# Reordering of the weight-stream and side-work schedule for a layer (the ORDER table), with new GpSimd cost constants in the planner

A Trainium2 kernel in Tile, reviewed for correctness before it was run.

## The reference

~~~python
import math
import jax, jax.numpy as jnp
from jax import lax
import numpy as np
D_MODEL = 1024
BATCH = 1
SEQ = 256
DEPTH = 2
N_META = 16
CHUNK = 128
PAD = CHUNK
ROPE_THETA = 10000.0
EPS = 1e-6
LB_FLOOR = 1e-30
RET_HEADS = 4
RET_DK = 128
RET_DV = 256
HG_HEADS = 8
HG_DK = 128
HG_DV = 128
DA_HEADS = 8
DA_DH = 64
DA_DV = 2 * DA_DH
N_BRANCH = 3
BRANCH_WIDTH = 1024
D_FF = 2816
CONV_W = 3
Q_BLOCK = 128
MASK_VALUE = -1e30
RET_QK_W = RET_HEADS * RET_DK
RET_V_W = RET_HEADS * RET_DV
HG_K_W = HG_HEADS * HG_DK
HG_V_W = HG_HEADS * HG_DV
DA_QK_W = DA_HEADS * 2 * DA_DH
DA_V_W = DA_HEADS * DA_DV
IN_SPLITS = (RET_QK_W, RET_QK_W, RET_V_W, RET_V_W, HG_K_W, HG_K_W, HG_V_W, HG_V_W, DA_QK_W, DA_QK_W, DA_V_W, N_BRANCH * D_MODEL)
IN_WIDTH = sum(IN_SPLITS)
F32 = jnp.float32
kernel_name = 'hybrid_retention_hgrn2_diffattn_block'
def _rms(x):
    xf = x.astype(F32)
    return xf * lax.rsqrt(jnp.mean(xf * xf, axis=-1, keepdims=True) + EPS)
def rms_norm(x, g):
    return (_rms(x) * g.astype(F32)).astype(x.dtype)
def rope(x, pos):
    d = x.shape[-1]
    inv = ROPE_THETA ** (-jnp.arange(0, d, 2, dtype=F32) / d)
    ang = pos.astype(F32)[:, None] * inv[None, :]
    cos = jnp.cos(ang)[None, :, None, :]
    sin = jnp.sin(ang)[None, :, None, :]
    x1, x2 = jnp.split(x, 2, axis=-1)
    return jnp.concatenate([x1 * cos - x2 * sin, x2 * cos + x1 * sin], axis=-1)
def to_chunks(x):
    b, l = x.shape[:2]
    return jnp.swapaxes(x.reshape((b, l // CHUNK, CHUNK) + x.shape[2:]), 0, 1)
def from_chunks(x):
    n, b = x.shape[:2]
    return jnp.swapaxes(x, 0, 1).reshape((b, n * CHUNK) + x.shape[3:])
def retention(q, k, v, gate, valid, pos):
    b = q.shape[0]
    q = rope(q, pos)
    k = jnp.where(valid[None, :, None, None], rope(k, pos) * RET_DK ** -0.5, 0.0)
    log_g = jnp.log1p(-jnp.exp2(-5.0 - jnp.arange(RET_HEADS, dtype=F32)))
    idx = jnp.arange(CHUNK, dtype=F32)
    gap = idx[:, None] - idx[None, :]
    intra = jnp.where(gap >= 0, jnp.exp(log_g[:, None, None] * jnp.maximum(gap, 0.0)), 0.0)
    q_dec = jnp.exp(log_g[:, None] * (idx[None, :] + 1.0))
    k_dec = jnp.exp(log_g[:, None] * (CHUNK - 1.0 - idx[None, :]))
    c_dec = jnp.exp(log_g * CHUNK)[None, :, None, None]
    def step(state, xs):
        qc, kc, vc = xs
        s = jnp.einsum('bqhd,bkhd->bhqk', qc, kc) * intra[None]
        o = jnp.einsum('bhqk,bkhe->bqhe', s, vc) + jnp.einsum('bqhd,hq,bhde->bqhe', qc, q_dec, state)
        state = c_dec * state + jnp.einsum('bkhd,hk,bkhe->bhde', kc, k_dec, vc)
        return state, o
    s0 = jnp.zeros((b, RET_HEADS, RET_DK, RET_DV), F32)
    _, o = lax.scan(step, s0, (to_chunks(q), to_chunks(k), to_chunks(v)))
    o = _rms(from_chunks(o)) * jax.nn.silu(gate)
    return o.reshape(b, -1, RET_V_W)
def hgrn2(q, f_logit, inp, gate, lb, valid):
    b = q.shape[0]
    lbh = lb.reshape(HG_HEADS, HG_DK)
    log_f = jnp.logaddexp(jnp.log(jnp.maximum(lbh, LB_FLOOR)), jnp.log1p(-lbh) + jax.nn.log_sigmoid(f_logit))
    k = (1.0 - lbh) * jax.nn.sigmoid(-f_logit)
    v = jnp.where(valid[None, :, None, None], inp, 0.0)
    causal = jnp.tril(jnp.ones((CHUNK, CHUNK), bool))[None, :, :, None, None]
    def step(state, xs):
        qc, kc, vc, lfc = xs
        cb = jnp.cumsum(lfc, axis=1)
        rel = cb[:, :, None] - cb[:, None, :]
        dec = jnp.where(causal, jnp.exp(jnp.where(causal, rel, 0.0)), 0.0)
        a = jnp.einsum('bqhd,bkhd,bqkhd->bhqk', qc, kc, dec)
        o = jnp.einsum('bhqk,bkhe->bqhe', a, vc) + jnp.einsum('bqhd,bhde->bqhe', qc * jnp.exp(cb), state)
        c_end = cb[:, -1]
        state = jnp.exp(c_end)[..., None] * state + jnp.einsum('bkhd,bkhe->bhde', kc * jnp.exp(c_end[:, None] - cb), vc)
        return state, o
    s0 = jnp.zeros((b, HG_HEADS, HG_DK, HG_DV), F32)
    _, o = lax.scan(step, s0, (to_chunks(q), to_chunks(k), to_chunks(v), to_chunks(log_f)))
    o = _rms(from_chunks(o)) * jax.nn.silu(gate)
    return o.reshape(b, -1, HG_V_W)
def diff_attention(q, k, v, lam_p, subln_g, lambda_init, valid, pos):
    b, l = q.shape[:2]
    lp = lam_p.astype(F32)
    lam = jnp.exp(jnp.sum(lp[0] * lp[1])) - jnp.exp(jnp.sum(lp[2] * lp[3])) + lambda_init
    q = rope(q.reshape(b, l, 2 * DA_HEADS, DA_DH), pos).reshape(b, l, DA_HEADS, 2, DA_DH) * DA_DH ** -0.5
    k = rope(k.reshape(b, l, 2 * DA_HEADS, DA_DH), pos).reshape(b, l, DA_HEADS, 2, DA_DH)
    n_blk = l // Q_BLOCK
    q_blocks = jnp.swapaxes(q.reshape(b, n_blk, Q_BLOCK, DA_HEADS, 2, DA_DH), 0, 1)
    key_pos = jnp.arange(l)
    def block(args):
        qb, bi = args
        s = jnp.einsum('bqhmd,bkhmd->bhmqk', qb, k)
        q_pos = bi * Q_BLOCK + jnp.arange(Q_BLOCK)
        allowed = (key_pos[None, :] <= q_pos[:, None]) & valid[None, :]
        p = jax.nn.softmax(jnp.where(allowed, s, MASK_VALUE), axis=-1)
        w = p[:, :, 0] - lam * p[:, :, 1]
        return jnp.einsum('bhqk,bkhe->bqhe', w, v)
    o = lax.map(block, (q_blocks, jnp.arange(n_blk)))
    o = jnp.swapaxes(o, 0, 1).reshape(b, l, DA_HEADS, DA_DV)
    o = _rms(o) * subln_g.astype(F32) * (1.0 - lambda_init)
    return o.reshape(b, l, DA_V_W)
def mixer(hn, w_in, w_branch, w_out, lb, lam_p, subln_g, lambda_init, valid, pos):
    b, l, _ = hn.shape
    proj = (hn @ w_in).astype(F32)
    offs = [int(o) for o in np.cumsum(IN_SPLITS)[:-1]]
    rq, rk, rv, rg, hq, hf, hi, hg, dq, dk, dv, mg = jnp.split(proj, offs, axis=-1)
    o_ret = retention(rq.reshape(b, l, RET_HEADS, RET_DK), rk.reshape(b, l, RET_HEADS, RET_DK),
                      rv.reshape(b, l, RET_HEADS, RET_DV), rg.reshape(b, l, RET_HEADS, RET_DV), valid, pos)
    o_hg = hgrn2(hq.reshape(b, l, HG_HEADS, HG_DK), hf.reshape(b, l, HG_HEADS, HG_DK),
                 hi.reshape(b, l, HG_HEADS, HG_DV), hg.reshape(b, l, HG_HEADS, HG_DV), lb, valid)
    o_da = diff_attention(dq.reshape(b, l, DA_HEADS, 2, DA_DH), dk.reshape(b, l, DA_HEADS, 2, DA_DH),
                          dv.reshape(b, l, DA_HEADS, DA_DV), lam_p, subln_g, lambda_init, valid, pos)
    branches = jnp.stack([o_ret, o_hg, o_da], axis=2)
    y_b = jnp.einsum('blnc,ncd->blnd', branches, w_branch.astype(F32))
    gates = jax.nn.sigmoid(mg.reshape(b, l, N_BRANCH, D_MODEL))
    y = jnp.sum(gates * y_b, axis=2)
    return y.astype(hn.dtype) @ w_out
def conv_ffn(hn, w_ffn_in, conv_w, conv_b, w_ffn_out, valid):
    l = hn.shape[1]
    u = jnp.where(valid[None, :, None], hn @ w_ffn_in, 0.0)
    up = jnp.pad(u, ((0, 0), (CONV_W - 1, 0), (0, 0)))
    c = conv_b + sum(conv_w[j] * up[:, j:j + l] for j in range(CONV_W))
    gate, val = jnp.split(c, 2, axis=-1)
    return (jax.nn.silu(gate) * val) @ w_ffn_out
def setup_inputs(seed: int = 0) -> dict:
    key = jax.random.key(seed)
    ks = jax.random.split(key, 16)
    def nrm(k, shape, scale):
        return jax.random.normal(k, shape, F32) * scale
    return {
        'x': nrm(ks[0], (BATCH, SEQ, D_MODEL), 1.0),
        'meta': nrm(ks[1], (N_META, D_MODEL), 1.0),
        'norm_mix_g': 1.0 + nrm(ks[2], (DEPTH, D_MODEL), 0.02),
        'w_in': nrm(ks[3], (DEPTH, D_MODEL, IN_WIDTH), D_MODEL ** -0.5),
        'w_branch': nrm(ks[4], (DEPTH, N_BRANCH, BRANCH_WIDTH, D_MODEL), BRANCH_WIDTH ** -0.5),
        'w_out': nrm(ks[5], (DEPTH, D_MODEL, D_MODEL), D_MODEL ** -0.5),
        'hg_lb': nrm(ks[6], (DEPTH, HG_K_W), 0.1),
        'da_lambda': nrm(ks[7], (DEPTH, 4, DA_DH), 0.1),
        'da_subln_g': 1.0 + nrm(ks[8], (DEPTH, DA_DV), 0.02),
        'norm_ffn_g': 1.0 + nrm(ks[9], (DEPTH, D_MODEL), 0.02),
        'w_ffn_in': nrm(ks[10], (DEPTH, D_MODEL, 2 * D_FF), D_MODEL ** -0.5),
        'ffn_conv_w': nrm(ks[11], (DEPTH, CONV_W, 2 * D_FF), CONV_W ** -0.5),
        'ffn_conv_b': nrm(ks[12], (DEPTH, 2 * D_FF), 0.01),
        'w_ffn_out': nrm(ks[13], (DEPTH, D_FF, D_MODEL), D_FF ** -0.5),
        'norm_final_g': 1.0 + nrm(ks[14], (D_MODEL,), 0.02),
    }
def reference(x, meta, norm_mix_g, w_in, w_branch, w_out, hg_lb, da_lambda, da_subln_g,
              norm_ffn_g, w_ffn_in, ffn_conv_w, ffn_conv_b, w_ffn_out, norm_final_g):
    b, s, d = x.shape
    l = PAD + s
    h = jnp.concatenate([jnp.zeros((b, PAD - N_META, d), x.dtype),
                         jnp.broadcast_to(meta[None].astype(x.dtype), (b, N_META, d)), x], axis=1)
    t = jnp.arange(l)
    valid = t >= PAD - N_META
    pos = t - (PAD - N_META)
    lb_soft = jax.nn.softmax(hg_lb.astype(F32), axis=0)
    lbs = jnp.cumsum(lb_soft, axis=0) - lb_soft[0]
    for li in range(DEPTH):
        lambda_init = 0.8 - 0.6 * math.exp(-0.3 * li)
        h = h + mixer(rms_norm(h, norm_mix_g[li]), w_in[li], w_branch[li], w_out[li], lbs[li],
                      da_lambda[li], da_subln_g[li], lambda_init, valid, pos)
        h = h + conv_ffn(rms_norm(h, norm_ffn_g[li]), w_ffn_in[li], ffn_conv_w[li], ffn_conv_b[li],
                         w_ffn_out[li], valid)
    h = rms_norm(h, norm_final_g)
    return h[:, PAD:]
_drawn_inputs = setup_inputs
def setup_inputs(seed=0):
    import zlib
    import numpy as np
    out = dict(_drawn_inputs(seed))
    spreads = {}
    factors = {'da_subln_g': 4.753,
     'norm_ffn_g': 2.723,
     'ffn_conv_b': 5.683,
     'norm_final_g': 8.311,
     'hg_lb': 8.0}
    for name, (base, spread) in spreads.items():
        noise = np.random.default_rng([zlib.crc32(name.encode()), seed]).standard_normal(out[name].shape)
        drawn = base * np.exp(spread * noise) if base else spread * noise
        out[name] = __import__('jax').numpy.asarray(drawn.astype(out[name].dtype))
    for name, factor in factors.items():
        out[name] = (out[name] * factor).astype(out[name].dtype)
    return out
~~~

## The kernel before

This version passed the check below.

Parts that the change does not touch are left out, as marked.

~~~python
import bisect
import heapq
import math
from contextlib import ExitStack
import numpy as np
import concourse.bass as bass
import concourse.tile as tile
from concourse import mybir
F32 = mybir.dt.float32
F32R = mybir.dt.float32r
U8 = mybir.dt.uint8
U16 = mybir.dt.uint16
AF = mybir.ActivationFunctionType
ALU = mybir.AluOpType
PSUM = bass.MemoryType.PSUM
ADD, SUB, MUL = ALU.add, ALU.subtract, ALU.mult
P = 128
DEPTH = 2
META = 16
SEQ = 256
T = META + SEQ
D = 1024
KD = D // P
FF = 2816
FK = FF // P
EPS = 1e-6
THETA = 10000.0
RET_HEADS, RET_DK = 4, 128
DA_DH = 64
MASKED = -1e30
LEVELS = (64, 32, 16, 8, 4, 2, 1)
QUADS = ((1, ((1, 0), (2, 1), (3, 2))), (3, ((3, 1),)), (2, ((2, 0), (3, 0))))
TAIL = T - 2 * P
BANK = 512
CHUNK_TILES = 8
SLOTS = 14
LEAD = 6.0
BEHIND = 8.0
MARGIN = 12.0
EARLY = 12.0
DEFER = 4
WARM = 11
MARKS = "+!*"
LATE = 3
BASE = {"rq": 0, "rk": 4, "rv": 8, "rg": 16, "hq": 24, "hf": 32, "hi": 40, "hg": 48,
        "dq": 56, "dk": 64, "dv": 72, "m0": 80, "m1": 88, "m2": 96}
def _pairs(name, lo, hi):
    return [(name, j) for j in range(lo, hi)]
ORDER = (
    _pairs("hq", 0, 2) + _pairs("hf", 0, 4) + _pairs("hg", 0, 4) + _pairs("hi", 0, 2)
    + [("+hga", 0), ("!hga", 0), ("+hgoa", 0)]
    + _pairs("hq", 2, 4)
    + _pairs("rg", 0, 4) + _pairs("rq", 0, 2) + _pairs("rk", 0, 2) + _pairs("hi", 2, 4) + _pairs("rv", 0, 2)
    + [("+hgb", 0)]
    + _pairs("rv", 2, 4)
    + [("!hgoa", 0), ("+ret", 0)]
    + _pairs("dq", 0, 2)
    + [("!hgb", 0)]
    + _pairs("m0", 0, 4) + _pairs("dv", 0, 2)
    + [("+hgob", 0)]
    + _pairs("dk", 0, 2)
    + [("+daa", 0), ("*b0", 0), ("!ret", 0), ("!hgob", 0)]
    + _pairs("dq", 2, 4) + _pairs("b0", 0, 2) + _pairs("dk", 2, 4) + _pairs("dv", 2, 4)
    + [("+dab", 0)]
    + _pairs("b0", 2, 4)
    + _pairs("m1", 0, 4)
    + [("*b1", 0)]
    + _pairs("b1", 0, 3)
    + [("!da", 0)]
    + _pairs("b1", 3, 4)
    + [("*b2", 0)]
    + _pairs("m2", 0, 4) + _pairs("b2", 0, 4) + _pairs("wo", 0, 4) + _pairs("fi", 0, 22)
    + _pairs("fo", 0, 4)
)
def _ktiles(name):
    return FK if name == "fo" else KD
def _turns(li):
    pairs = [x for x in ORDER if x[0][0] not in MARKS]
    if li == DEPTH - 1:
        pairs = [x for x in pairs if x[0] != "fo"]
    groups = [[x] for x in pairs]
    if li == 0:
        groups[:2] = [pairs[:2]]
    turned = [[pairs[pairs.index((name, 0)) + DEFER - 1]] for name in ("hq", "fi")]
    out = []
    for group in groups:
        if group == [("fo", 3)]:
            out.append([("fo", 3, k, f) for f in range(2) for k in range(FK)])
        else:
            nk = _ktiles(group[0][0])
            out.append([x + (k, f) for k in range(nk // 2) for x in group for f in range(2)])
            out[-1] += [x + (k, f) for x in group for k in range(nk // 2, nk) for f in range(2)]
            if group in turned:
                out[-1] = out[-1][nk:] + out[-1][:nk]
    if li == DEPTH - 1:
        out.append([("fo", j, k, f) for k in range(FK) for j in range(KD // 2) for f in range(2)])
    return out
STREAM = sum(2 * _ktiles(n) for n, _ in ORDER if n[0] not in MARKS)
LINE = 256
APART = (0, 200)
BLOCK = 64
ROOM = CHUNK_TILES * P + 2 * LINE // 4
T0 = META - 2
FULL = ("rk", "rv", "hf", "hi", "dk", "dv")
def _places(depth=DEPTH):
    wants = []
    for li in range(depth):
        for name, j, k, _ in sum(_turns(li), []):
            if name == "fo" and (li == DEPTH - 1 or j == 3):
                wants.append(None)
                continue
            short = li == DEPTH - 1 and name not in FULL
            wants.append(APART[short] + BLOCK * (name[0] == "b" or name in ("wo", "fo")) + 64 * (k % 4))
    out = []
    for c in range(0, len(wants), CHUNK_TILES):
        at, places = 0, []
        for want in wants[c : c + CHUNK_TILES]:
            if want is not None:
                at += (want // 4 - at) % (LINE // 4)
            places.append(at)
            at += P
        assert at <= ROOM
        out.append(places)
    return out
def _runs(places):
    runs = []
    for i, at in enumerate(places):
        if runs and at == runs[-1][1] + runs[-1][2] * P:
            runs[-1][2] += 1
        else:
            runs.append([i, at, 1])
    out = []
    for i, at, n in runs:
        if out and out[-1][4] == n and (out[-1][3] == 1 or at == out[-1][1] + out[-1][2] * out[-1][3]):
            if out[-1][3] == 1:
                out[-1][2] = at - out[-1][1]
            out[-1][3] += 1
        else:
            out.append([i, at, 0, 1, n])
    return out
def _rope_perm(d):
    out = []
    for q in range(d // 32):
        out += list(range(16 * q, 16 * q + 16))
        out += list(range(d // 2 + 16 * q, d // 2 + 16 * q + 16))
    return np.array(out)
def _columns(name, tile_):
    c = np.arange(tile_ * P, (tile_ + 1) * P)
    if name in ("rq", "rk"):
        return c[_rope_perm(128)]
    if name in ("dq", "dk"):
        p = _rope_perm(64)
        return c[np.concatenate([p, 64 + p])]
    return c
def _stream(w_in, w_branch, w_out, w_ffn_in, w_ffn_out):
    out = np.empty((DEPTH, STREAM, P, P), np.float32)
    for li in range(DEPTH):
        tiles = sum(_turns(li), [])
        for i, (name, j, k, f) in enumerate(tiles):
            if name in BASE:
                w, cols = w_in[li], _columns(name, BASE[name] + 2 * j + f)
            elif name in ("b0", "b1", "b2"):
                w, cols = w_branch[li][int(name[1])], _columns(name, 2 * j + f)
            elif name == "wo":
                w, cols = w_out[li], _columns(name, 2 * j + f)
            elif name == "fi":
                w, cols = w_ffn_in[li], _columns(name, j + f * FK)
            else:
# ... lines 169 to 173 left out
def _rope_tables(d, reps):
    f = np.float32
    inv = f(THETA) ** (-np.arange(0, d, 2, dtype=f) / f(d))
    ang = np.arange(T, dtype=f)[None, :] * inv[:, None].astype(f)
    cos, sin = np.cos(ang).astype(f), np.sin(ang).astype(f)
    perm = _rope_perm(d)
    c = np.concatenate([cos, cos])[perm]
    s = np.concatenate([-sin, sin])[perm]
    return np.tile(c, (reps, 1)), np.tile(s, (reps, 1))
C_COS_R, C_SIN_R, C_COS_D, C_SIN_D, C_MASK, C_IDENT, C_OWN, C_DECT, C_FIRST, C_SUM, C_MAP, C_END = \
    np.cumsum([0, T, T, T, T, T, P, P, P, 4 * META, 4 * META, 2]).tolist()
def _constants():
    f = np.float32
    c = np.zeros((P, C_END), f)
    c[:, C_COS_R : C_COS_R + T], c[:, C_SIN_R : C_SIN_R + T] = _rope_tables(RET_DK, 1)
    c[:, C_COS_D : C_COS_D + T], c[:, C_SIN_D : C_SIN_D + T] = _rope_tables(DA_DH, 2)
    k = np.arange(P)
    c[:, C_MASK + T - P : C_MASK + T] = np.where(k[None, :] <= k[:, None], 0.0, MASKED)
    c[:, C_IDENT : C_IDENT + P] = np.eye(P, dtype=f)
    lg = np.log1p(-np.exp2(-5.0 - np.arange(RET_HEADS, dtype=f))).astype(f)
    def decay(keys, queries):
        gap = (queries[None, :] - keys[:, None]).astype(f)
        d = np.exp(lg[None, :, None] * np.maximum(gap, 0)[:, None, :]) * f(RET_DK ** -0.5)
        return np.where(gap[:, None, :] >= 0, d, 0).astype(f)
    dec = decay(np.arange(P), np.arange(T)).reshape(P, RET_HEADS * T)
    c[:, C_OWN:C_DECT] = np.kron(np.eye(8), np.ones((TAIL, TAIL)))
    inside = decay(np.arange(TAIL), np.arange(TAIL))
    for i in range(2 * RET_HEADS):
        rows = slice(i * TAIL, (i + 1) * TAIL)
        c[rows, C_DECT + i * TAIL : C_DECT + (i + 1) * TAIL] = inside[:, i % RET_HEADS]
    hd, m, q = k[:, None] // (2 * META), k[:, None] // META % 2, k[:, None] % META
    to, key = k[None, : 4 * META] // META, k[None, : 4 * META] % META
    c[:, C_FIRST:C_SUM] = np.where((hd == to) & (key <= q), 0.0, MASKED)
    c[:, C_SUM:C_MAP] = (hd == to) & (key == q)
    c[:, C_MAP:] = np.concatenate([m == 0, m == 1], axis=1)
    def level(s, keys, queries):
        q, key = np.arange(queries)[None, :], np.arange(keys)[:, None]
        return ((key // (2 * s) == q // s) & (key % (2 * s) < s)).astype(f)
    def quads(s):
        key = np.arange(32)[:, None]
        block = key // (4 * s)
        out = []
        for n in range(32 // (4 * s)):
            for first, quarters in QUADS:
                keys = np.repeat([to for _, to in quarters], s)[None, :]
                out.append((block == n) & (key // s % 4 == keys))
            if s == 2:
                out.append(key // 2 == 4 * n + np.arange(4)[None, :])
        return np.concatenate(out, axis=1).astype(f)
    def odd(keys, queries):
        return (np.arange(keys)[:, None] == 2 * np.arange(queries)[None, :] + 1).astype(f)
    def even(keys, queries):
        return (np.arange(keys)[:, None] == np.arange(queries)[None, :] // 2 * 2).astype(f)
    lev = np.zeros((P, 3 * 64 + 192), f)
    block = [quads(2), quads(8), np.arange(32)[:, None] == 2 * np.arange(16)[None, :]]
    lev[:, :128] = np.tile(np.concatenate(block, axis=1), (4, 1))
    inner = [even(TAIL, 16), level(2, TAIL, 8), odd(TAIL, 8), level(4, TAIL, 8), level(8, TAIL, 8)]
    lev[:64, 3 * 64 :] = np.concatenate([np.kron(np.eye(4, dtype=f), x) for x in inner], axis=1)
    return c, dec, lev
S_GM, S_GF, S_LB, S_SUB, S_CW, S_CB, S_LAM, S_END = np.cumsum(
    [0, DEPTH * KD, DEPTH * KD, DEPTH * 8, DEPTH, DEPTH * 3 * 2 * FK, DEPTH * 2 * FK,
     DEPTH * 4 * DA_DH]).tolist()
def _small(norm_mix_g, norm_ffn_g, hg_lb, da_subln_g, ffn_conv_w, ffn_conv_b,
           da_lambda):
    def feat(a):
        a = a.reshape(-1, a.shape[-1] // P, P)
        return a.transpose(2, 0, 1).reshape(P, -1)
    parts = [feat(norm_mix_g), feat(norm_ffn_g), feat(hg_lb), feat(da_subln_g),
             feat(ffn_conv_w), feat(ffn_conv_b),
             np.broadcast_to(da_lambda.reshape(1, -1), (P, da_lambda.size))]
    return np.ascontiguousarray(np.concatenate(parts, axis=1))
def _layout(x, meta, norm_mix_g, w_in, w_branch, w_out, hg_lb, da_lambda, da_subln_g,
            norm_ffn_g, w_ffn_in, ffn_conv_w, ffn_conv_b, w_ffn_out, norm_final_g):
    h = np.concatenate([meta, x[0]], axis=0).T.reshape(KD, P, T).transpose(1, 0, 2)
    c, dec, lev = _constants()
    return {
        "h": np.ascontiguousarray(h).reshape(P, KD * T),
        "w": _stream(w_in, w_branch, w_out, w_ffn_in, w_ffn_out),
        "small": _small(norm_mix_g, norm_ffn_g, hg_lb, da_subln_g, ffn_conv_w,
                        ffn_conv_b, da_lambda),
        "const": c, "dec": dec, "lev": lev,
        "gl": np.ascontiguousarray(np.broadcast_to(norm_final_g.reshape(1, D), (P, D))),
    }
class _Op:
    __slots__ = ("engine", "run", "cost", "key", "func", "count", "tiles", "need", "after", "ready", "hold")
    def __init__(self, engine, run, cost, key, func, count):
        self.engine, self.run, self.cost, self.key, self.func, self.count = engine, run, cost, key, func, count
        self.tiles, self.need, self.after, self.ready, self.hold = {}, 0, [], 0.0, 0.0
class _Plan:
    CROSS = 0.15
    LAG = {("act", "pe"): 0.35, ("dve", "pe"): 0.35, ("pool", "pe"): 0.35, ("pe", "act"): 0.22, ("pe", "dve"): 0.22, ("pe", "pe"): 0.0, ("sp", "act"): 0.0, ("sp", "dve"): 0.0}
    FREE = 0.3
    SLACK = 0.6
    TURN = 0.09
    SWITCH = 1.3
    SHARED = 0.35
    PIECE = 256
    MANY = 200
    BEGIN = range(236, 338)
    SEMS = 0.0062
    SETS = {AF.Exp: "le", AF.Ln: "le", AF.Silu: "silu", AF.Sigmoid: "sigmoid"}
    def __init__(self, tc):
        self.tc, self.nc = tc, tc.nc
        self.ops, self.seen, self.tag, self.room = [], {}, {}, {}
        self.key = 0.0
        self.group = None
        self.psum = set()
        self.main = []
    def tile(self, pool, shape, dtype, tag, bufs, name):
        t = pool.tile(shape, dtype, tag=tag, name=name, bufs=bufs)
        n = t.tensor.name
        self.seen[n] = []
        if tag in ("main", "bank", "acc"):
            self.psum.add(n)
        self.tag[n] = tag
        self.room[tag] = bufs
        return t
    def _span(self, ap):
        step = ap.ap[0][0]
        lo = ap.offset % step
        hi = lo + 1 + sum((n - 1) * abs(s) for s, n in ap.ap[1:])
        if ap.dtype == U16:
            lo, hi = lo // 2, -(-hi // 2)
        if ap.tensor.name in self.psum:
            lo, hi = lo // BANK * BANK, -(-hi // BANK) * BANK
        return ap.tensor.name, lo, hi
    def add(self, engine, run, cost, outs, ins, func=None, count=0):
        op = _Op(engine, run, cost, self.key, func, count)
        deps = {}
        for aps, write in ((ins, False), (outs, True)):
            for ap in aps:
                n, lo, hi = self._span(ap)
                if n not in self.seen:
                    continue
                op.tiles[n] = True
                keep = []
                for e in self.seen[n]:
                    if e[0] < hi and lo < e[1] and (write or e[3]):
                        deps[e[2]] = True
                        if write and lo <= e[0] and e[1] <= hi:
                            continue
                    keep.append(e)
                keep.append((lo, hi, op, write))
                self.seen[n] = keep
        deps.pop(op, None)
        op.need = len(deps)
        for d in deps:
            d.after.append(op)
        self.ops.append(op)
        if self.group is not None:
            self.group.append(op)
        return op
    def hold(self, *tiles):
        for t in tiles:
            self.ops[-1].tiles[t.tensor.name] = True
    def queue(self, first, last):
        first.need += 1
        last.after.append(first)
    def in_turn(self, ops):
        taken, last = {}, {}
        for op in ops:
            for n in sorted(op.tiles):
                tag = self.tag[n]
                if n in taken:
                    self.queue(op, taken[n])
                    continue
                taken[n] = op
                if last.get(tag, op) is not op:
                    self.queue(op, last[tag])
                last[tag] = op
    def spread(self, ops, a, b):
        total = sum(o.cost + 0.25 for o in ops)
        at = 0.0
        for o in ops:
            o.key = a + (b - a) * at / total
            at += o.cost + 0.25
    def order(self):
        times, mains = [m.key for m in self.main], set(self.main)
        for op in self.ops:
            i = bisect.bisect_right(times, op.key - EARLY) - 1
            if i >= 0 and op not in mains:
                self.queue(op, self.main[i])
        left = {}
        for op in self.ops:
# ... lines 358 to 406 left out
                    if e == "pe" and op not in mains:
                        if visit:
                            r -= 1000.0
                        else:
                            t = max(t, op.ready + op.hold)
                    if found is None or (t, r, c) < found[:3]:
                        found = (t, r, c, op)
                if later[e]:
                    t1 = later[e][0][0]
                    if found is None or t1 < found[0]:
                        found = (t1, 0.0, -1, None)
                if found is not None and (best is None or found[0] < best[0]):
                    best = found + (e,)
            if best is None:
                raise RuntimeError("no order: " + str([(e, [o.tiles for _, o in now[e]][:4]) for e in now]))
            t, _, c, op, e = best
            if op is None:
                engines[e] = t
                continue
            now[e].remove((c, op))
            cost = op.cost
            if e == "pe":
                cost += self.TURN * (visit and op in mains)
                visit = op not in mains
            if op.func == "both" and shared > t:
                cost += min(shared - t, self.SHARED * cost)
            if op.func in self.SETS and self.SETS[op.func] != tables:
                tables = self.SETS[op.func]
                cost += self.SWITCH
                if tables == "le":
                    out.append(None)
                    todo += 1
            for n in op.tiles:
                if n not in held:
                    held.add(n)
                    f = free[self.tag[n]]
                    f.remove(min(f))
            engines[e] = t + cost
            if op.func == "shared":
                shared = t + cost
            self.busy[e] += cost
            taken += op.count * (1 + self.SEMS)
            done = t + cost + (2.0 if e == "sp" else 0.0) + (1.0 if op.func == "turn" else 0.0)
            for n in op.tiles:
                left[n] -= 1
                if left[n] == 0:
                    free[self.tag[n]].append(done + self.FREE + (self.SLACK if self.tag[n] in ("bank", "acc") else 0.0))
            for o in op.after:
                o.need -= 1
                o.ready = max(o.ready, done + self.LAG.get((e, o.engine), self.CROSS) + (self.SLACK if o.engine == "pe" != e and o not in mains else 0.0))
                if o.need == 0:
                    push(o)
            if op.run is not None:
                out.append(op)
            else:
                todo -= 1
        return out
    def issue(self):
        order = [None] + self.order()
        with self.tc.manual_schedule():
            for op in order:
                if op is None:
                    self.nc.scalar.preload_act_table_set("natural_log_exp_and_others")
                else:
                    op.run()
class _Engine:
    def __init__(self, plan, engine, name, fixed, each):
        self.plan, self.engine, self.name, self.fixed, self.each = plan, engine, name, fixed, each
    def _kind(self, method, args, ins):
        if method == "activation":
            return args[2]
        if self.name == "pool" and method not in ("memset", "tensor_copy"):
            return "shared"
        if method == "dma_start_transpose":
            return "turn"
        if method in ("tensor_tensor", "scalar_tensor_tensor") and not any(x.tensor.name in self.plan.psum for x in ins):
            return "both"
    def __getattr__(self, method):
        f = getattr(self.engine, method)
        def call(*args, **kw):
            aps = [(k, x) for k, x in list(enumerate(args)) + list(kw.items()) if isinstance(x, bass.AP)]
            outs = [x for k, x in aps if k in (0, "out", "accum_out")]
            ins = [x for k, x in aps if k not in (0, "out", "accum_out")]
            n = math.prod(outs[0].shape[1:])
            cost = self.fixed + self.each * n
            if self.name == "act" and ins[0].dtype == U16 and ins[0].tensor.name not in self.plan.psum:
                cost += 0.33e-3 * n
            if self.name == "act":
                cost += 0.093 * (len(aps) - 2) - (0.043 if ins[0].tensor.name in self.plan.psum else 0.0)
            elif method == "partition_all_reduce":
                cost = 0.5 + 5.9e-3 * n
            elif self.name == "pool" and method == "tensor_copy":
                cost += 0.3
            elif self.name == "pool" and method != "memset":
                cost += 1.1 + 0.7e-3 * n
            if method == "scalar_tensor_tensor":
                cost += 0.06
            if method == "reciprocal":
                cost += 7 * self.each * n
            elif method == "tensor_tensor_scan":
                cost += self.each * n
            elif method == "transpose":
                cost = 0.08
            elif method == "matmul" and args[1].dtype == F32R:
                cost = max(0.107, 0.458e-3 * n)
            elif method == "matmul":
                cost = max(0.214 if args[1].shape[-1] > 32 else 0.07, 4 * n / 2312)
            elif method == "dma_start_transpose":
                cost = 1.5
            elif method == "dma_start":
                cost = self.fixed + self.each * n * outs[0].shape[0]
            count = self.name == "pe" and (2 if method == "transpose" or args[1].dtype == F32R else 4)
            self.plan.add(self.name, lambda: f(*args, **kw), cost, outs, ins, self._kind(method, args, ins), count)
        return call
class _Weights:
    def __init__(self, plan, pool, w, act, dve, sp):
        self.plan, self.pool, self.w = plan, pool, w
        self.act, self.dve, self.sp = act, dve, sp
        self.used = 0
        self.places = _places()
    def part(self, t, at, step, runs, n):
        return bass.AP(t.tensor, t.offset + at, [list(t.ap[0]), [max(step, 1), runs], [1, n * P]])
    def next(self):
        c, i = divmod(self.used, CHUNK_TILES)
        self.used += 1
        if i == 0:
            due = self.plan.key
            room = [P, ROOM]
            raw = self.plan.tile(self.pool, [P, CHUNK_TILES * P], F32, "wraw", 3, f"wraw{c}")
            hi = self.plan.tile(self.pool, room, F32R, "whi", 4, f"whi{c}")
            lo = self.plan.tile(self.pool, room, F32R, "wlo", 4, f"wlo{c}")
            self.plan.key = due - LEAD
            pieces = 1 if c > 1 else 2
            for p in range(pieces):
                n = CHUNK_TILES // pieces
                cols = slice(p * n * P, (p + 1) * n * P)
                self.sp.dma_start(raw[:, cols], self.w[c][:, cols])
                for first, at, step, runs, each in _runs(self.places[c][p * n : (p + 1) * n]):
                    src = raw[:, (p * n + first) * P : (p * n + first + runs * each) * P].rearrange("p (r x) -> p r x", r=runs)
                    self.act.activation(self.part(hi, at, step, runs, each), src, AF.Copy)
                    self.dve.tensor_tensor(out=self.part(lo, at, step, runs, each), in0=src, in1=self.part(hi, at, step, runs, each).bitcast(F32), op=SUB)
            self.plan.key = due
            self.cut = hi, lo
        hi, lo = self.cut
        at = self.places[c][i]
        return hi[:, at : at + P], lo[:, at : at + P]
    def chunk(self):
        for _ in range(CHUNK_TILES):
            self.next()
        return self.cut
def build(tc, a, depth=DEPTH, probe=None):
    with ExitStack() as ctx:
        plan = _Plan(tc)
        _trace(ctx, tc, plan, a, depth, probe or {})
        plan.issue()
    return plan
def _trace(ctx, tc, plan, a, depth, probe):
    nc = tc.nc
    act = _Engine(plan, nc.scalar, "act", 0.094, 0.833e-3)
    dve = _Engine(plan, nc.vector, "dve", 0.068, 1.042e-3)
    pe = _Engine(plan, nc.tensor, "pe", 0.0, 4 / 2400)
    pool = _Engine(plan, nc.gpsimd, "pool", 0.04, 0.85e-3)
    sync = _Engine(plan, nc.sync, "sp", 0.06, 4 / 300e3)
    act_queue = _Engine(plan, nc.scalar, "act", 0.06, 0.0)
    cp = ctx.enter_context(tc.tile_pool(name="cp", bufs=1))
    wp = ctx.enter_context(tc.tile_pool(name="wp", bufs=3))
    sp = ctx.enter_context(tc.tile_pool(name="sp", bufs=SLOTS))
    gp = ctx.enter_context(tc.tile_pool(name="gp", bufs=3))
    tp = ctx.enter_context(tc.tile_pool(name="tp", bufs=2))
    mp = ctx.enter_context(tc.tile_pool(name="mp", bufs=2, space=PSUM))
    bp = ctx.enter_context(tc.tile_pool(name="bp", bufs=2, space=PSUM))
    weights = _Weights(plan, wp, a["w"], act, dve, sync)
    serial = [0]
    def new(pool_, shape, dt, tag, bufs, name):
        serial[0] += 1
        return plan.tile(pool_, shape, dt, tag, bufs, f"{name}_{serial[0]}")
    def fixed(shape, name, dt=F32):
        return new(cp, shape, dt, name, 1, name)
    def slot(name, dt=F32):
        return new(sp, [P, 4 * T], dt, "slot", SLOTS, name)
    def slot4(name, dt=F32):
        return slot(name, dt).rearrange("p (a t) -> p a t", a=4)
    def gate_tile(name):
# ... lines 590 to 742 left out
    def products(xs, name, j, t0=0):
        if name in BASE or name == "fi":
            norm.next()
        if ahead:
# ... lines 747 to 750 left out
        to = {x: ps[x[0]][:, x[1], :] for x in {x[1::2] for x in tiles}}
        if (name, j) == ("fo", 3):
            to[j, 1] = main()[:, 1, :]
        cost = 3 * 0.458e-3 * (T - t0)
# ... lines 755 to 767 left out
        plan.key = clock[0] - 1.0
        if (name, j) == ("fo", 3):
            return [to[j, f] for f in range(2)]
        ahead.extend(ps[i] for i in ps if i != j)
# ... lines 772 to 838 left out
    for li in range(depth):
# ... lines 840 to 855 left out
        def ret_tail():
            q, k = (st[n][:, :, 2 * P :].unsqueeze(1).to_broadcast([P, 2, 4, TAIL]) for n in ("rq", "rk"))
            ks = temp(P, "tw")
            twice = lambda t: t.rearrange("p (e h t) -> p e h t", e=2, h=4)
# ... lines 860 to 868 left out
        def ret_head(hd):
            q, k, vt, gate = st["rq"], st["rk"], st["rvt"], st["rg"]
            if hd == 0:
                st["dec"] = slot4("dec")
# ... lines 873 to 904 left out
        def hg_heads(b):
            hs = range(4)
            col = lambda t, hd: t[:, li, 4 * b + hd : 4 * b + hd + 1]
            k, q = st[f"hf{b}"], st[f"hq{b}"]
            total = st[f"he{b}"]
            for hd in hs:
# ... lines 911 to 947 left out
            for i, s in reversed(list(enumerate(LEVELS))):
# ... lines 949 to 951 left out
                if s in (2, 8):
# ... lines 953 to 967 left out
                    def spread_out(s=s, each=each, width=width, wide=wide):
                        wide = wide.rearrange("p (g n x) -> p g n x", g=8, n=each)
                        to = near.rearrange("p g (n t) -> p g n t", n=each)
                        m0 = 0 if s == 2 else 64
                        mask = lev[:, m0 : m0 + each * width].rearrange("p (n x) -> p n x", n=each).unsqueeze(1).to_broadcast([P, 8, each, width])
                        c = 0
                        for quarter, listed in QUADS:
# ... lines 975 to 1124 left out
        def da_first(b):
            q, k = st[f"dq{b}"], st[f"dk{b}"]
            scale = DA_DH ** -0.5
            x = temp(T + P + TAIL, "wts")
# ... lines 1129 to 1150 left out
        def da_heads(b, heads):
            q, k, vt, out = st[f"dq{b}"], st[f"dk{b}"], st[f"dvt{b}"], st[f"da{b}"]
            scale = DA_DH ** -0.5
            a1s = [temp(T + P + TAIL, "wts") for _ in heads]
# ... lines 1155 to 1216 left out
        def da_tail(b):
            o, out = st[f"do{b}"].rearrange("p g h t -> p (g h t)"), st[f"da{b}"]
            wt = bank("wt")
            pe.transpose(wt[:, :P], st[f"dt{b}"].rearrange("p g h t -> p (g h t)"), ident)
# ... lines 1221 to 1269 left out
        def final():
            turns.pop(0)
            le_set()
            hi, lo = st["ghi"], st["glo"]
            accs = [[acc_bank("fo") for _ in range(2)], [bank("fo") for _ in range(2)]]
            plan.key = clock[0] - 6.0
            gain = gate_tile("gain").rearrange("p k t -> p (k t)")[:, :D]
# ... lines 1277 to 1321 left out
        for name, j in ORDER:
            if name == "+ret":
                behind(ret_tail, "ret", 2)
                for hd in range(RET_HEADS):
                    behind(lambda: ret_head(hd), "ret", 2)
            elif name in ("+hga", "+hgb"):
                b = "ab".index(name[3])
                st[f"hgo{b}"] = behind(lambda: hg_heads(b), "hg" + name[3])
            elif name in ("+hgoa", "+hgob"):
                behind(st["hgo" + str("ab".index(name[4]))], "hgo" + name[4])
            elif name in ("+daa", "+dab"):
                b = "ab".index(name[3])
                st[f"da{b}"] = slot4("da")
                behind(lambda: da_first(b), "da", 2)
                for hd in (0, 2):
                    behind(lambda: da_heads(b, (hd, hd + 1)), "da", 2)
                behind(lambda: da_tail(b), "da", 2)
            elif name[0] == "!":
                settle(name[1:])
            elif name[0] == "*":
                plan.key = clock[0] - MARGIN
                n = name[1:]
                if n == "b2":
                    blocks = [st["da0"], st["da1"]]
                else:
                    t = st["rg" if n == "b0" else "hg"]
                    blocks = [t[:, 0:4, :], t[:, 4:8, :]]
                st["x" + n] = split_blocks(n, blocks, t0)
# ... lines 1350 to 1353 left out
            if name in BASE:
                lo = 0 if name in FULL else t0
                ps = products(lambda k: x_tile(k, norm.folded), name, j, lo)
                if name in ("rg", "hg", "m0", "m1", "m2"):
                    if j == 0:
                        st[name] = gate_tile(name)
# ... lines 1360 to 1367 left out
                    else:
                        evacuate(g, ps)
                        act.activation(g, g, AF.Silu)
                elif name in ("rq", "rk"):
                    rotate(block(name)[:, two, lo:], ps, 0)
                elif name in ("dq", "dk"):
                    t = block(f"{name}{j // 2}")
                    rotate(t[:, two, lo:], ps, 1)
                    if lo and j % 2:
                        pool.memset(t[:, :, :lo], 0.0)
                elif name == "rv":
                    if j == 0:
                        st["rvt"] = [slot("rvt")[:, : 8 * P].rearrange("p (c e) -> p c e", c=2) for _ in range(2)]
# ... lines 1381 to 1384 left out
                    if j == 3:
                        st["rvs"] = tail_tokens(st["tails"])
                elif name in ("hi", "dv"):
                    n = name[0] + "v"
                    b = j // 2
# ... lines 1390 to 1395 left out
                    act.activation(tails[:, 0], ps[:, :, 2 * P :], AF.Copy)
                    if name == "dv":
                        act.activation(tails[:, 1], ps[:, :, P : P + TAIL], AF.Copy)
                    to_tokens(ps, st[f"{n}t{b}"], (j % 2) * 2 * P)
                    if j % 2:
                        st[f"{n}s{b}"] = tail_tokens(st["tails"])
                else:
# ... lines 1403 to 1408 left out
                    if lo and j % 2:
                        pool.memset(t[:, :, :lo], 0.0)
            elif name in ("b0", "b1", "b2"):
                ps = products(st["x" + name], name, j, t0)
                g = st["m" + name[1]][:, both, t0:]
                yy = block(f"y{j // 2}")[:, two, t0:]
                if name == "b0":
                    tt(yy, ps, g, MUL)
                else:
                    tt(g, ps, g, MUL)
                    tt(yy, yy, g, ADD)
                    if name == "b2":
                        if j == 0:
                            st["yhi"] = [slot4("yhi", F32R) for _ in range(2)]
                            st["ylo"] = [slot4("ylo", F32R) for _ in range(2)]
                        split(st["yhi"][j // 2][:, two, t0:], st["ylo"][j // 2][:, two, t0:], yy)
            elif name == "wo":
                hi, lo = st["yhi"], st["ylo"]
                ps = products(lambda k: (hi[k // 4][:, k % 4, :], lo[k // 4][:, k % 4, :]), name, j, t0)
# ... lines 1428 to 1434 left out
                if j == 3:
                    norm.finish()
                    norm.take([6, 7])
            elif name == "fi":
                if last and j == FK // 2:
                    plan.key = clock[0]
# ... lines 1441 to 1486 left out
def kernel(**inputs):
# ... lines 1488 to 1492 left out
    for name, v in arrays.items():
        feed[f"in_{name}"] = v
        args[name] = nc.dram_tensor(f"in_{name}", v.shape, mybir.dt.from_np(v.dtype), kind="ExternalInput").ap()
    args["out"] = nc.dram_tensor("out", (P, 2 * D), F32, kind="ExternalOutput").ap()
# ... lines 1497 to 1502 left out
~~~

## The change

The change interleaves the projection pairs more finely with the retention, HGRN2 and differential-attention side work, so that TensorE always has weight tiles to run while other engines finish each branch. Gates, values and queries are moved one pair at a time, and `*b2` is delayed until most of `m2` has run. The planner also charges GpSimd copies 0.6 µs more through `COPY`, and gains a `SUMS` term for partition reductions, so that its order follows measured times more closely.

~~~diff
--- before.py
+++ after.py
@@ -47,31 +47,19 @@
 def _pairs(name, lo, hi):
     return [(name, j) for j in range(lo, hi)]
 ORDER = (
     _pairs("hq", 0, 2) + _pairs("hf", 0, 4) + _pairs("hg", 0, 4) + _pairs("hi", 0, 2)
-    + [("+hga", 0), ("!hga", 0), ("+hgoa", 0)]
-    + _pairs("hq", 2, 4)
-    + _pairs("rg", 0, 4) + _pairs("rq", 0, 2) + _pairs("rk", 0, 2) + _pairs("hi", 2, 4) + _pairs("rv", 0, 2)
-    + [("+hgb", 0)]
-    + _pairs("rv", 2, 4)
-    + [("!hgoa", 0), ("+ret", 0)]
-    + _pairs("dq", 0, 2)
-    + [("!hgb", 0)]
-    + _pairs("m0", 0, 4) + _pairs("dv", 0, 2)
-    + [("+hgob", 0)]
-    + _pairs("dk", 0, 2)
-    + [("+daa", 0), ("*b0", 0), ("!ret", 0), ("!hgob", 0)]
-    + _pairs("dq", 2, 4) + _pairs("b0", 0, 2) + _pairs("dk", 2, 4) + _pairs("dv", 2, 4)
-    + [("+dab", 0)]
-    + _pairs("b0", 2, 4)
-    + _pairs("m1", 0, 4)
-    + [("*b1", 0)]
-    + _pairs("b1", 0, 3)
-    + [("!da", 0)]
-    + _pairs("b1", 3, 4)
-    + [("*b2", 0)]
-    + _pairs("m2", 0, 4) + _pairs("b2", 0, 4) + _pairs("wo", 0, 4) + _pairs("fi", 0, 22)
-    + _pairs("fo", 0, 4)
+    + [("+hga", 0), ("!hga", 0)] + _pairs("hq", 2, 3) + _pairs("rg", 0, 4) + _pairs("hq", 3, 4)
+    + [("+hgoa", 0)] + _pairs("rq", 0, 1) + _pairs("rk", 0, 1) + _pairs("rv", 0, 1) + _pairs("rq", 1, 2)
+    + _pairs("hi", 2, 3) + _pairs("rk", 1, 2) + _pairs("hi", 3, 4) + _pairs("rv", 1, 2) + [("+hgb", 0)]
+    + _pairs("rv", 2, 3) + [("!hgoa", 0)] + _pairs("rv", 3, 4) + [("+ret", 0)] + _pairs("dq", 0, 1)
+    + _pairs("dv", 0, 1) + _pairs("dq", 1, 2) + [("!hgb", 0)] + _pairs("m0", 0, 2) + _pairs("dv", 1, 2)
+    + [("+hgob", 0)] + _pairs("dk", 0, 2) + _pairs("m0", 2, 3) + [("+daa", 0), ("*b0", 0), ("!ret", 0)]
+    + _pairs("m0", 3, 4) + _pairs("dq", 2, 3) + _pairs("b0", 0, 1) + [("!hgob", 0)] + _pairs("b0", 1, 2)
+    + _pairs("dk", 2, 3) + _pairs("dq", 3, 4) + _pairs("dk", 3, 4) + _pairs("dv", 2, 4) + [("+dab", 0)]
+    + _pairs("b0", 2, 4) + _pairs("m1", 0, 4) + [("*b1", 0)] + _pairs("b1", 0, 3) + [("!da", 0)]
+    + _pairs("b1", 3, 4) + _pairs("m2", 0, 3) + [("*b2", 0)] + _pairs("m2", 3, 4) + _pairs("b2", 0, 4)
+    + _pairs("wo", 0, 4) + _pairs("fi", 0, 22) + _pairs("fo", 0, 4)
 )
 def _ktiles(name):
     return FK if name == "fo" else KD
 def _turns(li):
@@ -263,8 +251,10 @@
     CROSS = 0.15
     LAG = {("act", "pe"): 0.35, ("dve", "pe"): 0.35, ("pool", "pe"): 0.35, ("pe", "act"): 0.22, ("pe", "dve"): 0.22, ("pe", "pe"): 0.0, ("sp", "act"): 0.0, ("sp", "dve"): 0.0}
     FREE = 0.3
     SLACK = 0.6
+    SUMS = 0.0
+    COPY = 0.6
     TURN = 0.09
     SWITCH = 1.3
     SHARED = 0.35
     PIECE = 256
@@ -493,11 +483,11 @@
                 cost += 0.33e-3 * n
             if self.name == "act":
                 cost += 0.093 * (len(aps) - 2) - (0.043 if ins[0].tensor.name in self.plan.psum else 0.0)
             elif method == "partition_all_reduce":
-                cost = 0.5 + 5.9e-3 * n
+                cost = 0.5 + 5.9e-3 * n + self.plan.SUMS
             elif self.name == "pool" and method == "tensor_copy":
-                cost += 0.3
+                cost += 0.3 + self.plan.COPY
             elif self.name == "pool" and method != "memset":
                 cost += 1.1 + 0.7e-3 * n
             if method == "scalar_tensor_tensor":
                 cost += 0.06
~~~

## The check

The check is the build for the chip, then a run in the instruction-level simulator with its race detector on. The run must end, and the outputs must be finite and agree with the reference within bounds. The ways it can end:

A. it passes
B. a data race: two accesses to the same memory (SBUF, PSUM or DRAM) that nothing orders, a PSUM bank conflict among them
C. a semaphore race: a wait that different increments can meet, or an increment or clear that is not ordered with a wait and can change what the wait sees
D. deadlock or hang: instructions wait on each other for ever, whether the build finds the cycle, the simulator stops, or the run times out
E. NaN or inf turns up in an output or on the way
F. wrong values: finite, but they differ from the reference by more than the check allows
G. a read of memory that was never written or still holds another tile's data, or an access out of bounds
H. the build refuses the kernel: no space, an operand or instruction that the hardware rules do not allow, or a check of the builder such as low-precision accumulation
I. the chip stops the program with an error

## The review, before the run

`ORDER` is read by the host layout (`_turns`, `_stream`) and by the trace loop, so weights and consumers move together. The risk is in the trace: dependences follow trace order, and Python state in `st` is bound in trace order.

**Weight stream: safe.** Each BASE, `b*`, `wo` and `fi` pair has 16 tiles, which is two chunks of 8. Permuting such pairs keeps every chunk inside one name, or inside the first merged `hq` group, which is unchanged. Room per chunk is at most 1024 + 63 + 48 = 1135 columns, below `ROOM` = 1152. `turned` still selects `hf` 1 and `fi` 3.

**Producers before side work: safe.** `behind` appears to trace its body at once, because `st[f"hgo{b}"] = behind(...)` stores a result that `+hgoa` later runs.
- `+hgb` follows `hq` 2–3, `hf` and `hi` 2–3.
- `+ret` follows all of `rg`, `rq`, `rk` and `rv`.
- `+daa` follows `dq`, `dk` and `dv` 0–1, and `+dab` follows 2–3.
- `*b0` follows `+ret`, `*b1` follows `+hgob`, and `*b2` follows `!da`.

**Gate tiles: safe as far as shown.** `hg`, `rg` and `m0` overlap. `m1` starts after `*b0` and the last `b0`, and `m2` starts after the last `b1`.

**Slots and planner.** Lifetimes shift among the 14 `slot` buffers, and a bad shift would raise "no order". Most moves are one or two pairs, so this is a small risk. `COPY` and `SUMS` alter only costs, not recorded dependences. PSUM spans are still rounded to whole banks in `_span`.

**`st["tails"]`: the least trusted place.** Three projections share this one key. `rv` collects tails over `j` = 0..3 and ends with `if j == 3: st["rvs"] = tail_tokens(st["tails"])`. `hi` and `dv` collect over two pairs and end with `st[f"{n}s{b}"] = tail_tokens(st["tails"])`.

The old order was `hi` 2, `hi` 3, `rv` 0, `rv` 1, `+hgb`, `rv` 2, `rv` 3, so no `hi` or `dv` fell inside the `rv` series. The new order is `rv` 0, `rq` 1, `hi` 2, `rk` 1, `hi` 3, `rv` 1, `+hgb`, `rv` 2, `!hgoa`, `rv` 3.

Worked through:
- `rv` 0 copies its 16 tail tokens into the current tails tile.
- `hi` 2 either binds a fresh tile to the key or writes into the same one.
- `hi` 3 finishes `hvs1` from it.
- `rv` 1..3 then add to whatever the key now names.
- `rvs` is transposed from that tile, and the part belonging to `rv` 0 is no longer there.

Two consecutive 128-wide `rv` tiles make one retention head, since `RET_DV` is 256. So head 0 would use `hi` tail data, or leftover columns, in place of its own values for tokens 256..271. These are the last 16 output rows, and it happens in both layers. Per-head RMS does not hide wrong value vectors, and the error passes through `b0`, the residual and the FFN.

The planner cannot object, because every access is to a legitimate tile and is ordered as traced. Nothing races, and the result is finite if all columns of the substituted tile were written.

The omitted lines at `rv` and `hi` could change the form of the failure. If the `hi` tile is only 64 columns wide, the `rv` copy fails on shape while building. If its second half is never written, the transpose reads uninitialised bytes. A separate tile per name would make the order legal, but both visible `tail_tokens(st["tails"])` calls argue against that.

**Other interleavings: safe.** `dv` 0 and `dv` 1 have no `rv` or `hi` between them. `hi` 2 and `hi` 3 have only `rk` 1 between them. `hq` 2 and `hq` 3 are separated by `rg`, but appear to use a block named by projection and half. The split `rq`, `rk`, `dq` and `dk` write blocks named by projection.

Chances: A 9, B 2, C 1, D 4, E 5, F 62, G 7, H 9, I 1.

Forecast: F

## The result

The version gave wrong values.

~~~text
output 0 (1, 256, 1024): relative error 2.082e-02 (under 2e-2 is asked for); farthest at (0, 255, 904): -2.823887586593628 for -7.079094409942627
~~~

## The repair

A later version passed the same check. Against the failing version:

~~~diff
--- before.py
+++ after.py
@@ -43,20 +43,20 @@
 MARKS = "+!*"
 LATE = 3
 BASE = {"rq": 0, "rk": 4, "rv": 8, "rg": 16, "hq": 24, "hf": 32, "hi": 40, "hg": 48,
         "dq": 56, "dk": 64, "dv": 72, "m0": 80, "m1": 88, "m2": 96}
 def _pairs(name, lo, hi):
     return [(name, j) for j in range(lo, hi)]
 ORDER = (
     _pairs("hq", 0, 2) + _pairs("hf", 0, 4) + _pairs("hg", 0, 4) + _pairs("hi", 0, 2)
     + [("+hga", 0), ("!hga", 0)] + _pairs("hq", 2, 3) + _pairs("rg", 0, 4) + _pairs("hq", 3, 4)
-    + [("+hgoa", 0)] + _pairs("rq", 0, 1) + _pairs("rk", 0, 1) + _pairs("rv", 0, 1) + _pairs("rq", 1, 2)
-    + _pairs("hi", 2, 3) + _pairs("rk", 1, 2) + _pairs("hi", 3, 4) + _pairs("rv", 1, 2) + [("+hgb", 0)]
+    + [("+hgoa", 0)] + _pairs("rq", 0, 1) + _pairs("rk", 0, 1) + _pairs("rq", 1, 2)
+    + _pairs("hi", 2, 3) + _pairs("rk", 1, 2) + _pairs("hi", 3, 4) + _pairs("rv", 0, 2) + [("+hgb", 0)]
     + _pairs("rv", 2, 3) + [("!hgoa", 0)] + _pairs("rv", 3, 4) + [("+ret", 0)] + _pairs("dq", 0, 1)
     + _pairs("dv", 0, 1) + _pairs("dq", 1, 2) + [("!hgb", 0)] + _pairs("m0", 0, 2) + _pairs("dv", 1, 2)
     + [("+hgob", 0)] + _pairs("dk", 0, 2) + _pairs("m0", 2, 3) + [("+daa", 0), ("*b0", 0), ("!ret", 0)]
     + _pairs("m0", 3, 4) + _pairs("dq", 2, 3) + _pairs("b0", 0, 1) + [("!hgob", 0)] + _pairs("b0", 1, 2)
     + _pairs("dk", 2, 3) + _pairs("dq", 3, 4) + _pairs("dk", 3, 4) + _pairs("dv", 2, 4) + [("+dab", 0)]
     + _pairs("b0", 2, 4) + _pairs("m1", 0, 4) + [("*b1", 0)] + _pairs("b1", 0, 3) + [("!da", 0)]
     + _pairs("b1", 3, 4) + _pairs("m2", 0, 3) + [("*b2", 0)] + _pairs("m2", 3, 4) + _pairs("b2", 0, 4)
     + _pairs("wo", 0, 4) + _pairs("fi", 0, 22) + _pairs("fo", 0, 4)
 )
~~~

## Why

The fault is an interleaving in `ORDER` that splits a series of writes collected under one shared Python key. The failing order has `_pairs("rv", 0, 1)` first. Then come `_pairs("hi", 2, 3)`, `_pairs("hi", 3, 4)` and only then `_pairs("rv", 1, 2)`.

The `rv` branch collects its tail tokens over `j` = 0..3. It turns them into token rows once, at the end: `if j == 3: st["rvs"] = tail_tokens(st["tails"])`. The branch for `hi` and `dv` uses the same key and finishes on the odd pair: `if j % 2: st[f"{n}s{b}"] = tail_tokens(st["tails"])`.

The trace runs in `ORDER` order, so the events per layer are these:
- `rv` 0 puts the tails of value tiles 0 and 1 under `st["tails"]`.
- `hi` 2 and `hi` 3 use the key for their own tails and complete `hvs1`.
- `rv` 1, 2 and 3 write under the key as it then stands.
- At `rv` 3 `tail_tokens` reads it, and the tails of `rv` 0 are not there.

Each `rv` pair is two 128-wide tiles, which is one retention head, since `RET_V_W` over four heads is 256. So head 0 uses foreign values for tokens 256..271. `TAIL` is `T - 2 * P` = 272 - 256 = 16.

The output drops the 16 meta tokens, so those tokens are output rows 240..255. The tool's farthest point, `(0, 255, 904)`, is in the last of these rows. Because the reference is causal, errors in these last tokens cannot reach earlier rows. That fits a relative error only just over the bound, 2.082e-02 against 2e-2.

The planner and the race detector had nothing to report. Every access was to an allocated tile and was ordered as traced; only the meaning of the data was wrong. The outputs were finite, so no never-written, NaN-filled bytes showed up in the result.

The repair drops `_pairs("rv", 0, 1)` from its place before `rq` 1 and writes `_pairs("rv", 0, 2)` after `hi` 3. Leaving out `rk` 1 and `!hgoa`, the sequence is then `hi` 2, `hi` 3, `rv` 0, `rv` 1, `+hgb`, `rv` 2, `rv` 3, with no `hi` or `dv` inside the `rv` series. The move cures this version's values and does not merely silence the check.

The hazard remains in the code. The shared key still puts an unwritten condition on `ORDER`, and separate keys for `rv` and `hi`/`dv` would lift it between those two; `hi` and `dv` would still share one (not run).

The repair leaves `COPY`, `SUMS`, the delayed `*b2`, the split `dq`, `dk`, `dv` and `m0` pairs and every other reordered entry as they were in the failing version. The repaired version passed with them, so they do not cause the failure by themselves.

The evidence does not settle whether `hi` 2 bound a new tile to the key or wrote into the old one, because the binding lines are left out. It also does not settle exactly which columns stood in place of `rv` 0. One layout that would be finite has `hi` 2's 32 columns in the place of `rv` 0's. That is an inference.

## On a chip

The same wrong values would be expected on a chip, because the traced instructions themselves read the wrong tails, and no timing or checker rule is involved. This rests on the code and the simulator run; nothing was run on a chip.

## The review in hindsight

The review was right in both cause and letter. The deciding step was listing the three visible users of `st["tails"]` and writing out the new order as `rv` 0, `rq` 1, `hi` 2, `rk` 1, `hi` 3, `rv` 1. It also placed the damage in the last 16 output rows, where the tool's farthest point lies.

One real weakness is size. The review said that per-head RMS "does not hide wrong value vectors", but it did not estimate the error over the whole output. One head of four in one branch, over 16 of 256 rows, came out at 2.082e-02 against a bound of 2e-2. The forecast of F held by a small margin that the review did not discuss.

## What to carry to other kernels

When a change reorders a schedule table, list every dictionary entry that is bound by one item and read by a later one. Check that no item of another series that uses the same key falls between them. A dependence tracker that works on tiles cannot see a reused name: every access can be legal and ordered while the values are wrong. A fault that touches only the tail rows can land very near a relative-error bound, so compare the position of the farthest point with the rows the suspect data feeds.
